# A change to a kernel

A Trainium2 kernel in raw Bass. Each change is traced through the code before it is run; then its result is given, and at the end why.

## The inputs

From the reference program:

~~~python
D_MODEL = 1024
BATCH = 1
SEQ = 512
DEPTH = 1
CHUNK = 64
Q_BLOCK = 128
HEAD_DIM = 64
H_FOX = 8
H_CHK = 8
W_FOX = H_FOX * HEAD_DIM
W_CHK = H_CHK * HEAD_DIM
LEFT_CHUNKS = 8
MAX_REL = 128
N_REL = 2 * MAX_REL + 1
N_BRANCH = 2
D_FF = 4 * D_MODEL
EPS = 1e-6
NEG = -1e30
N_IN = 3 * W_FOX + H_FOX + 3 * W_CHK + N_BRANCH * D_MODEL
SPLITS = tuple(np.cumsum([W_FOX, W_FOX, W_FOX, H_FOX, W_CHK, W_CHK, W_CHK]).tolist())
DEPTH_2 = 2
N_EVEN = (DEPTH_2 + 1) // 2
N_ODD = DEPTH_2 // 2
DN_ALPHA = (2.0 * DEPTH_2) ** 0.25
DN_BETA = (8.0 * DEPTH_2) ** -0.25
LN_EPS = 1e-5
RMS_EPS = 1e-6
GLA_HEADS = 4
GLA_DK = 64
GLA_DV = 128
GLA_GATE_RANK = 16
GLA_TAU = 16.0
GLA_QK = GLA_HEADS * GLA_DK
GLA_V = GLA_HEADS * GLA_DV
GLA_SPLITS = (GLA_QK, GLA_QK, GLA_V, GLA_V, GLA_GATE_RANK)
GLA_IN = sum(GLA_SPLITS)
GLA_OFFSETS = tuple(int(o) for o in np.cumsum(GLA_SPLITS)[:-1])
RW_HEADS = 8
RW_N = 64
RW_W = RW_HEADS * RW_N
RW_DECAY_RANK = 64
RW_A_RANK = 64
RW_GATE_RANK = 160
def setup_inputs(seed=0):
    out = dict(first_inputs(seed))
    for name, value in second_inputs(seed + 1).items():
        if name != "x":
            out[name + "_2"] = value
    return out
def setup_inputs(seed=0):
    import zlib
    import numpy as np
    out = dict(_drawn_inputs(seed))
    spreads = {}
    factors = {'norm1': 7.732,
     'norm2': 3.188,
     'gla_gate_b_2': 7.721,
     'gla_norm_g_2': 8.0,
     'rwkv_w2_2': 2.979,
     'rwkv_a0_2': 8.0,
     'rwkv_k_k_2': 8.0,
     'rwkv_k_a_2': 8.0,
     'rwkv_r_k_2': 3.261,
     'rwkv_ln_g_2': 8.0,
     'rwkv_ln_b_2': 8.0,
     'mla_q_norm_g_2': 8.0,
     'mla_w_q_b_2': 3.131,
     'mla_kv_norm_g_2': 8.0}
    for name, (base, spread) in spreads.items():
        noise = np.random.default_rng([zlib.crc32(name.encode()), seed]).standard_normal(out[name].shape)
        drawn = base * np.exp(spread * noise) if base else spread * noise
        out[name] = __import__('jax').numpy.asarray(drawn.astype(out[name].dtype))
    for name, factor in factors.items():
        out[name] = (out[name] * factor).astype(out[name].dtype)
    return out
~~~

## The kernel

This version passes the check below. Parts that the changes do not touch are left out, as marked.

~~~python
import math
from contextlib import ExitStack
import numpy as np
import concourse.bass as bass
from concourse import mybir
F32 = mybir.dt.float32
F32R = mybir.dt.float32r
BF16 = mybir.dt.bfloat16
I32 = mybir.dt.int32
ACT = mybir.ActivationFunctionType
ALU = mybir.AluOpType
AX = mybir.AxisListType
P = 128
T = 512
D = 1024
KD = D // P
NT = T // P
HD = 64
C32 = 32
NCH = T // C32
# ... lines 21 to 28 left out
    def __init__(self, sem):
        self.sem, self.base = sem, 0
    def at(self, n):
        return self.sem, n + self.base
class Chain:
    def __init__(self, eng, signal, before=0):
        self.eng, self.counter, self.before, self.n = eng, signal, before, 0
# ... lines 36 to 40 left out
    def __init__(self, nc, ctx):
        self.nc, self.ctx, self.counters, self.stage_no = nc, ctx, {}, 0
    def sb(self, ctx, name, shape, dtype=F32, side="left"):
        return ctx.enter_context(self.nc.sbuf_tensor(f"{name}_{self.stage_no}", shape, dtype, side=side))
    def alias(self, name, shape, dtype, at):
        return self.nc.alloc_sbuf_tensor_at(f"{name}_{self.stage_no}", shape, dtype, offset=at)
    def ps(self, ctx, name, shape):
        return ctx.enter_context(self.nc.psum_tensor(f"{name}_{self.stage_no}", shape, F32))
    def sig(self, name):
        if name not in self.counters:
            self.counters[name] = Signal(self.ctx.enter_context(self.nc.semaphore(name)))
        return self.counters[name]
    def ended(self, **counts):
        for name, n in counts.items():
            self.counters[name].base += n
        self.stage_no += 1
# ... lines 57 to 61 left out
    nc, ctx = core.nc, core.ctx
    core.x = core.sb(ctx, "x", [P, KD, T])
    core.ident = core.sb(ctx, "ident", [P, P])
    core.ident16 = core.sb(ctx, "ident16", [P, P], BF16)
    core.ones = core.sb(ctx, "ones", [P, P])
    core.mean_ones = core.sb(ctx, "mean_ones", [P, P])
    core.head_ones = core.sb(ctx, "head_ones", [P, P])
    core.head_ident = core.sb(ctx, "head_ident", [P, HD])
    core.causal_mask = core.sb(ctx, "causal_mask", [P, P], BF16)
    core.chunk_mask = core.sb(ctx, "chunk_mask", [P, P], BF16)
    core.tri = core.sb(ctx, "tri", [P, 3, P])
    core.in_chunk = core.sb(ctx, "in_chunk", [P, CPT, HD])
    core.scan_keep = core.sb(ctx, "scan_keep", [P, T])
    core.pick_pair_head = core.sb(ctx, "pick_pair_head", [P, 4, P])
    core.of_own_chunk = core.sb(ctx, "of_own_chunk", [P, 3, C32])
# ... lines 77 to 87 left out
    places, at = [], 0
# ... lines 89 to 94 left out
    core.places, core.row_tiles = places, -(-at // P)
    core.vec = core.sb(ctx, "vec", [P, core.row_tiles * P])
    core.v = {name: core.vec[:, at:at + n] for name, _, at, n in places}
# ... lines 98 to 136 left out
    core.AH = core.sb(ctx, "act_hi", [P, KD, T], F32R)
    core.AL = core.sb(ctx, "act_lo", [P, KD, T], F32R)
class Span:
    def __init__(self, signal, n):
        self.sem, self.before = signal.sem, signal.base
        signal.base += n
    def at(self, n):
        return self.sem, n + self.before
class Part:
    def __init__(self, g, kt, tiles, pieces, width):
        self.g, self.kt, self.tiles, self.pieces, self.width, self.n = g, kt, tiles, pieces, width, kt * tiles * width
        assert self.n <= KD * P
class Weights:
    LOADS = 3
    def __init__(self, core, ctx):
        self.parts, self.arrivals, self.issued = [], [0] * self.LOADS, 0
        self.raw = [core.sb(ctx, f"w32_{n}", [P, KD * P]) for n in range(self.LOADS)]
        self.landed = [core.sig(f"w_landed{n}") for n in range(self.LOADS)]
        self.hi, self.lo, self.used = core.sig("w_hi_ready"), core.sig("w_lo_ready"), core.sig("w_used")
    def add(self, kt, tiles, pieces, width=P):
# ... lines 157 to 165 left out
        for k0, kt, at, width, src in part.pieces:
# ... lines 167 to 179 left out
    def __init__(self, weights, name, tiles, kt, pieces, group=1):
        self.name, self.tiles, self.kt, self.group = name, tiles, kt, group
        self.parts = [weights.add(kt, min(group, tiles - u), pieces(u)) for u in range(0, tiles, group)]
# ... lines 183 to 189 left out
        last = u % self.group == self.group - 1 or u == self.tiles - 1
        return self.part(u) if k == self.kt - 1 and last else None
    def factors(self, g, s, k):
        (w_hi, w_lo), at = g.split_of(self.part(s.u)), (s.u % self.group * self.kt + k) * P
# ... lines 194 to 196 left out
    def __init__(self, weights, name, kt, pieces, together=1):
        self.name, self.tiles, self.kt, self.group, self.together = name, NT, kt, NT, together
        self.parts = [weights.add(2, 1, pieces(k), T) for k in range(0, kt, 2)]
# ... lines 200 to 210 left out
WHOLE = slice(0, T)
HALVES = (slice(0, T // 2), slice(T // 2, T))
EDGE = 4
class Sub:
    def __init__(self, job, u, cols, group=1):
        self.job, self.u, self.cols, self.group = job, u, cols, group
        self.starts = [job.starts(u, k) if cols.start == 0 else None for k in range(job.kt)]
        self.ends = [job.ends(u, k) if cols.stop == T else None for k in range(job.kt)]
class Gemm:
    BANKS, FEW = 6, 2
    def __init__(self, core, ctx, jobs, norms=(), first_parts=9, slots=5, few_banks=None, bank=None, given=0):
        self.core, self.ctx, self.weights, self.jobs, self.early = core, ctx, core.weights, jobs, first_parts
# ... lines 223 to 226 left out
        self.first, self.end = jobs[0].parts[0].g, jobs[-1].parts[-1].g + 1
        self.subs = []
        tiles = [(j, u) for j in jobs for u in range(j.tiles)]
        starts = {j.name: next(n for n, tile in enumerate(tiles) if tile[0] is j) for j in jobs}
        starts["end"] = len(tiles)
# ... lines 232 to 249 left out
        self.bank = bank or [core.ps(ctx, f"acc{r}", [P, T]) for r in range(self.BANKS)]
        few, before = False, {}
# ... lines 252 to 339 left out
        block = self.ctx.enter_context(self.core.nc.Block())
        @block.sync
        def _(e):
            for hook in hooks:
                hook.sync_first(e)
            w.loads_before(e, self.end + w.LOADS)
        @block.gpsimd
        def _(e):
            for hook in hooks:
                hook.gpsimd_first(e)
            for hook in hooks:
                hook.gpsimd(e)
# ... lines 352 to 411 left out
    def scalar_after(self, e, n):
        return
# ... lines 414 to 429 left out
    def __init__(self, dst, func=None, scale=1.0):
        self.dst, self.func, self.scale = dst, func or ACT.Copy, scale
# ... lines 432 to 448 left out
    def __init__(self, dst, share, shift, first=0):
        self.dst, self.share, self.shift, self.shifted = dst, share, shift, shift.shifted
        self.rest = shift.rest[:, first:first + share.shape[1]]
# ... lines 452 to 462 left out
    def __init__(self, core, ctx, shares, shifted):
        self.shares, self.shifted = shares, shifted
        self.rest = core.sb(ctx, "shift_rest", [P, sum(share.shape[1] for share in shares)])
        self.made = Span(core.sig("shift_made"), 1 + len(shares))
# ... lines 467 to 478 left out
    def __init__(self, core, alpha=1.0, x_ready=always):
        self.x, self.alpha, self.x_ready = core.x, alpha, x_ready
# ... lines 481 to 490 left out
    def __init__(self, r, y, high, low):
        self.r, self.y, self.high, self.low = r, y, high, low
# ... lines 493 to 512 left out
    def __init__(self, gate, y, high, low):
        self.gate, self.y, self.high, self.low = gate, y, high, low
# ... lines 515 to 539 left out
    def __init__(self, gates, y, high, low, gates_ready):
        self.gates, self.y, self.high, self.low, self.gates_ready = gates, y, high, low, gates_ready
# ... lines 542 to 549 left out
        first, second, y = self.gates[:, i, :], self.gates[:, i + KD, :], self.y[:, i % 2, :]
# ... lines 551 to 564 left out
    def __init__(self, core, src, high, low, after=(-1,) * KD):
        self.src, self.high, self.low, self.after = src, high, low, after
        self.hi, self.lo = Span(core.sig("lead_hi"), len(after)), Span(core.sig("lead_lo"), len(after))
    def scalar_after(self, e, n):
        for k, after in enumerate(self.after):
            if after == n:
                e.activation(self.high(k), self.src(k), ACT.Copy).then_inc(self.hi.sem, 1)
    def vector_after(self, e, n):
        for k, after in enumerate(self.after):
# ... lines 574 to 580 left out
    def __init__(self, core, tile, func, after):
        self.tile, self.func, self.after = tile, func, after
        self.done = Span(core.sig("through"), len(after))
    def scalar_after(self, e, n):
        for k, after in enumerate(self.after):
            if after == n:
                e.activation(self.tile(k), self.tile(k), self.func).then_inc(self.done.sem, 1)
# ... lines 588 to 590 left out
    def __init__(self, k, cols, h, after, before):
        self.k, self.cols, self.h, self.after, self.before = k, cols, h, after, before
class Norm(Hook):
    RING, LATE_SQUARES = T * 4, False
    def __init__(self, core, src, n, squares, high=None, low=None, in_place=True, g=None, b=None, eps=0.0, features=D,
                 spans=HALVES, level=(-1, -1), root=(0, 0), scale=(-1, -1), ready=None, readers=(), lane=0, free=None, free_bank=None):
        self.core, self.src, self.n, self.high, self.low, self.in_place = core, src, n, high, low, in_place
        self.g, self.b, self.eps, self.features, self.spans, self.ready = g, b, eps, features, spans, ready
        self.squares, self.level_after, self.root_before = squares, level, root
# ... lines 600 to 632 left out
        bank, at = (self.core.stat_bank[h], T // 2) if self.H == 2 else (self.core.stat_bank[1], 0)
# ... lines 634 to 649 left out
        squares = self.squares_of(q)
# ... lines 651 to 679 left out
        sums, level, at = self.sums_of(h), self.stat_of(h, 0), h * self.quarter
# ... lines 681 to 691 left out
        x, root = self.src(k)[:, self.spans[h]], self.root_of(h)
# ... lines 693 to 746 left out
    def __init__(self, core, mean=(0, 0), centre=(-1, -1), **kinds):
# ... lines 748 to 814 left out
def norm_space(core, ctx, layer_norms=True, at=None, bank=None):
# ... lines 816 to 821 left out
    core.norm_squares = buffer("norm_squares", [P, Norm.RING])
    core.norm_stat = buffer("norm_stat", [P, 2, 3, P])
    if layer_norms:
        core.norm_total = buffer("norm_total", [P, T])
    else:
        core.norm_y = buffer("norm_y", [P, 4, T // 2])
    core.stat_bank = bank or [core.ps(ctx, f"norm_bank{n}", [P, T]) for n in range(2)]
def tile_of(x, at=0):
    return lambda k: x[:, at + k, :]
def operand_of(high, low, at=0):
    return lambda s, k: (high[:, at + k, :], low[:, at + k, :])
def behind(core, gemm, name, before, **kinds):
    tail = gemm.edges[name, "tail"]
# ... lines 835 to 841 left out
    tail, head, a, b, kinds = behind(core, g, name, before, g=g_vec, in_place=in_place, eps=1e-6)
# ... lines 843 to 1090 left out
    def keep(self, e, t):
        e.wait_ge(*self.turned_x.at(t + 1))
        for half in range(2):
            e.tensor_copy(self.core.x[:, 4 * half:4 * half + 4, t * P:(t + 1) * P],
                          self.raw_banks(t)[half][:, :].rearrange("p (k f) -> p k f", f=P)).then_inc(self.kept_x.sem, 1)
# ... lines 1096 to 1276 left out
    def scalar_after(self, e, n):
        if n == self.n + 1:
            e.wait_ge(*self.steps.at(2))
            e.activation(self.mag[:, :], self.mag[:, :], ACT.Exp, scale=-1.0).then_inc(self.exps.sem, 1)
            e.wait_ge(*self.exps.at(1))
            e.activation(self.soft[:, :], self.mag[:, :], ACT.Ln, bias=1.0).then_inc(self.exps.sem, 1)
# ... lines 1283 to 1320 left out
class Rope(Hook):
# ... lines 1322 to 1428 left out
    def scalar_after(self, e, n):
        if n == self.first + self.STEPS + 1:
            e.wait_ge(*self.made.at(self.STEPS + 1))
            e.activation(self.cosine[:, :], self.shifted[:, :], ACT.Sin).then_inc(self.table.sem, 1)
            e.activation(self.sine[:, :], self.angle[:, :], ACT.Sin, scale=self.sign[:, 0:1]).then_inc(self.table.sem, 1)
class RopeFirst(Hook):
    def __init__(self, rope):
        self.rope = rope
# ... lines 1437 to 1439 left out
    def __init__(self, signal, names):
        self.counter, self.names = signal, list(names)
        self.index = {name: n + 1 for n, name in enumerate(self.names)}
        assert len(self.index) == len(self.names)
        self.marked = 0
    def mark(self, instruction, name):
        assert self.names[self.marked] == name, (self.names[self.marked], name)
        self.marked += 1
        instruction.then_inc(self.counter.sem, 1)
    def at(self, name, it=0, ahead=0):
        return self.counter.at(it * len(self.names) + (ahead * len(self.names) + self.index[name]))
# ... lines 1451 to 1453 left out
    def __init__(self, signal, names):
        super().__init__(signal, len(names))
        self.index, self.marked = {name: n + 1 for n, name in enumerate(names)}, 0
    def mark(self, instruction, name):
        self.marked += 1
        assert self.index[name] == self.marked, (name, self.marked)
        instruction.then_inc(self.sem, 1)
    def of(self, name):
        return self.at(self.index[name])
GLA_HEADS, GLA_RANK, GLA_EXP = 4, 16, 40.0
class Gla(Hook):
# ... lines 1465 to 1506 left out
    def gpsimd(self, e):
        e.wait_ge(*self.free)
        e.dma_start(self.w2[:, :], self.weights).then_inc(self.loaded.sem, 16)
# ... lines 1510 to 1534 left out
    def low_rank_gates(self, e):
        e.wait_ge(*self.loaded.at(16))
# ... lines 1537 to 1541 left out
    def turn_keys(self, e, p):
        e.wait_ge(*self.dve.of(f"kx{p}"))
# ... lines 1544 to 1558 left out
    def updates(self, e, t):
        e.wait_ge(*self.values_there)
        for p in range(2):
            e.wait_ge(*self.pool.of(f"kx{p}{t}"))
# ... lines 1563 to 1623 left out
    def decay_sums(self, e, p):
# ... lines 1625 to 1629 left out
        e.wait_ge(*dve.of(f"scan{p}"))
# ... lines 1631 to 1667 left out
    def normalize(self, e, t):
# ... lines 1669 to 1672 left out
        e.wait_ge(*dve.of(f"sum{t}"))
# ... lines 1674 to 1677 left out
        if t:
            e.wait_ge(*self.pe.of(f"Y{t - 1}"))
# ... lines 1680 to 1683 left out
        e.wait_ge(*self.act.of(f"root{t}"))
        dve.mark(e.tensor_tensor(heads(self.y[:, :]), heads(self.y[:, :]), spread(root, P, 2), ALU.mult), f"normed{t}")
    def keep(self, e, t):
        e.wait_ge(*self.pe.of(f"Y{t}"))
# ... lines 1688 to 1726 left out
    def roots(self, e, t):
        act = self.act
        e.wait_ge(*self.pe.of(f"O{t}"))
        if t:
            e.wait_ge(*self.dve.of(f"sum{t - 1}"))
        for j in range(2):
            act.mark(e.activation(self.of_half(self.square[:, :], j), self.bank[4 + j][:, 0:2 * P].rearrange("p (h f) -> p h f", h=2),
                                  ACT.Square), f"square{'ab'[j]}{t}")
# ... lines 1735 to 1745 stand in the diff
        for dst, src in ((self.wa[0:HD, :], w2), (self.wa[HD:P, :], a2), (self.g2[:, :], g2[0:P]),
# ... lines 1747 to 1827 stand in the diff
        ka = [core.sb(c, f"rw_ka{j}", [P, NT, 2, P]) for j in J]
        Ms = [[core.sb(c, f"rw_M{j}{s}", [P, NT, C32]) for s in range(2)] for j in J]
# ... lines 1830 to 1835 left out
        block = c.enter_context(nc.Block())
        def bank_of(name):
            return bank[number[name] % BANKS]
# ... lines 1839 to 1844 left out
        def taker(name):
            s, p = name.split(".")
            if s[:2] == "MT":
# ... lines 1848 to 1857 stand in the diff
            def decays(p):
                e.wait_ge(*dve.of(f"scan.{p}"))
                pool.mark(e.tensor_tensor(cx[:, :], cw[:, :], decay[:, p, :], ALU.subtract), f"cx.{p}")
            def keys(p):
                e.wait_ge(*dve.of(f"kx.{p}"))
                e.wait_ge(*act.of(f"En.{p}"))
                if p >= 2:
                    e.wait_ge(*pe.of(f"TV.{p - 2}"))
                pool.mark(e.tensor_tensor(kh[p % 2][:, :], k2, En[:, :], ALU.mult), f"kh.{p}")
            def decayed(p):
                e.wait_ge(*dve.of(f"Q.{p}"))
# ... lines 1869 to 1871 left out
                for ch in range(CPT):
                    first = 0 if ch else 1
                    g = of_chunks(G, p, ch).rearrange("p (t k) -> p t k", k=HD)[:, first:, :]
                    e.wait_ge(*dve.of(f"G{ch}.{p}"))
                    last = e.tensor_tensor(g, g, spread(last_w[:, p, CPT * first + ch - 1:NCH - 1:CPT], HD, 2), ALU.mult)
                pool.mark(last, f"G_decayed.{p}")
            def step(pair):
                if pair(2) is not None:
                    decays(pair(2))
# ... lines 1881 to 1886 stand in the diff
            def free(name):
                n = number[name]
                if n >= BANKS:
                    e.wait_ge(*taker(fills[n - BANKS]))
            def fill(name, emit, *needs):
                free(name)
                for need in needs:
                    e.wait_ge(*need)
                pe.mark(emit(bank_of(name)), name)
            def fill_both(s, p, tiles, out, lhsT, rhs):
                for j in J:
                    free(f"{s}{j}.{p}")
                for t in tiles:
                    for j in J:
                        rows, cols = slice(HD * j, HD * j + HD), slice(t * P, (t + 1) * P)
# ... lines 1902 to 1904 left out
            def over_chunks(lhsT, rhs, width):
                def emit(b):
                    for t in range(NT):
                        for ch in range(CPT):
                            rows = slice(C32 * ch, C32 * ch + C32)
# ... lines 1910 to 1913 left out
            def sums_of_chunks(s, p, *products):
                for ch in range(CPT):
                    free(f"{s}{ch}.{p}")
                for t in range(NT):
                    for n, (lhsT, rhs) in enumerate(products):
                        for ch in range(CPT):
                            rows, b = slice(C32 * ch, C32 * ch + C32), bank_of(f"{s}{ch}.{p}")
# ... lines 1921 to 1925 left out
            def turn(src):
                def emit(b):
                    for t in range(NT):
                        last = e.transpose(b[:, t * P:(t + 1) * P], src[:, t * P:(t + 1) * P], core.ident[:, :])
                    return last
                return emit
            def norm_sums(p):
                if p:
                    e.wait_ge(*dve.of(f"BONUS.{p - 1}"))
                e.wait_ge(*act.of(f"sq.{p}"))
# ... lines 1936 to 1939 left out
            def norm_roots(p):
                e.wait_ge(*act.of(f"root.{p}"))
                for t in range(NT):
                    last = e.matmul(ready_bank[:, t * P:(t + 1) * P], core.pick_pair_head[:, t, :], norm[:, 2, :],
                                    start=True, stop=True)
                pe.mark(last, f"ROOT.{p}")
# ... lines 1946 to 1951 stand in the diff
                    free(f"MT{j}.{p}")
                a, b = ar[p % 2][:, 0, :], bh[p % 2]
                for t in range(NT):
                    for n, (left, right) in enumerate(((a, b), (b, a))):
                        for ch in range(CPT):
                            cols = slice(t * P + C32 * ch, t * P + C32 * ch + C32)
                            for j in J:
                                rows, out = slice(HD * j, HD * j + HD), bank_of(f"MT{j}.{p}")[C32 * ch:C32 * ch + C32, :]
# ... lines 1960 to 1963 left out
            def level(p, power):
                for j in J:
# ... lines 1966 to 1970 left out
                    both = TX[power.bit_length() % 2 ^ 1]
# ... lines 1972 to 1991 left out
            def begin(p):
                fill(f"TA.{p}", turn(ar[p % 2][:, 0, :]))
                fill(f"TB.{p}", turn(bh[p % 2]))
                e.wait_ge(*dve.of(f"rh.{p}"))
                score_both("BA", p, bh[p % 2])
                e.wait_ge(*pool.of(f"kh.{p}"))
                score_both("KAa", p, kh[p % 2])
            def keys(p):
                score_both("KAb", p, kh[p % 2])
                fill(f"TK.{p}", turn(kh[p % 2]))
                fill(f"TV.{p}", turn(rw[:, 8 + p, :]))
            def values(p):
                e.wait_ge(*act.of(f"TV.{p}"))
                for j in J:
                    def emit(b):
                        for t in range(NT):
                            last = e.matmul(b[:, t * HD:(t + 1) * HD], ka[j][:, t, 0, :], tok_v[:, t, HD * j:HD * j + HD],
                                            start=True, stop=True)
                        return last
# ... lines 2011 to 2029 left out
            def outputs(p):
                def emit(b):
# ... lines 2032 to 2039 left out
            def step(pair):
                tail, chain, ahead = pair(0), pair(1), pair(2)
# ... lines 2042 to 2051 left out
                if ahead is not None:
                    norm_sums(ahead)
                if tail is not None:
                    values(tail)
# ... lines 2056 to 2061 stand in the diff
                if tail is not None:
                    queries(tail)
                if ahead is not None:
                    norm_roots(ahead)
# ... lines 2066 to 2070 left out
                    additions(tail)
                if ahead is not None:
# ... lines 2073 to 2095 stand in the diff
                dve.mark(e.reciprocal(norm[:, 1, :], norm[:, 0, :]), f"inverse.{p}")
            def keys(p):
                e.wait_ge(*pe.of(f"ROOT.{p}"))
                dve.mark(tt(kk, kk, ready_bank[:, :], ALU.mult), f"kk.{p}")
                e.wait_ge(*act.of(f"Ex.{p}"))
                e.wait_ge(*dve.of(f"kk.{p}"))
# ... lines 2102 to 2105 left out
                e.wait_ge(*act.of(f"En.{p}"))
                e.wait_ge(*dve.of(f"bb.{p}"))
                dve.mark(tt(bh[p % 2][:, :], kk, En[:, :], ALU.mult), f"bh.{p}")
            def queries(p):
# ... lines 2110 to 2112 left out
                e.wait_ge(*pe.of(f"BONUS.{p}"))
                dve.mark(tt(o[:, o_at + p, :], ready_bank[:, :], rw[:, 8 + p, :], ALU.mult), f"BONUS.{p}")
            def matrices(p):
                for j in J:
                    TX = TXs[p % 2][j]
# ... lines 2118 to 2120 left out
                for j in J:
                    TX = TXs[p % 2][j]
                    e.wait_ge(*dve.of(f"T{j}.{p}"))
                    dve.mark(tt(TX[1][:, :, 1, :], TX[0][:, :, 0, :], spread(ident, NT), ALU.add), f"X1{j}.{p}")
            def squares(p):
                for j in J:
                    e.wait_ge(*pe.of(f"T2{j}.{p}"))
                    dve.mark(e.tensor_copy(TXs[p % 2][j][1][:, :, 0, :], own(f"T2{j}.{p}")[:, :, 0, :]), f"T2{j}.{p}")
# ... lines 2129 to 2153 left out
            def keep_queries(p):
                e.wait_ge(*pe.of(f"Q.{p}"))
# ... lines 2156 to 2163 left out
            def step(pair):
                tail, chain, ahead = pair(0), pair(1), pair(2)
# ... lines 2166 to 2170 left out
                if chain is not None:
                    squares(chain)
# ... lines 2173 to 2186 stand in the diff
                if tail is not None:
                    keep_queries(tail)
                if ahead is not None:
                    keys(ahead)
                if tail is not None:
                    keep_transitions(tail)
                if chain is not None:
# ... lines 2194 to 2199 stand in the diff
            def keep(name, dst, src):
                e.wait_ge(*pe.of(name))
                act.mark(e.activation(dst, src, ACT.Copy), name)
            def powers(p, power, dst):
# ... lines 2204 to 2209 stand in the diff
                e.wait_ge(*dve.of(f"kk0.{p}"))
                act.mark(e.activation(t_sq[:, :], kk, ACT.Square), f"sq.{p}")
            def exponentials(p):
                if p:
# ... lines 2214 to 2223 stand in the diff
            def begin(p):
                e.wait_ge(*pe.of(f"TA.{p}"))
                e.activation(av[0][:, :, 0:HD], tiles4(f"TA.{p}")[:, :, 0:HD], ACT.Copy)
                keep(f"TA.{p}", av[1][:, :, 0:HD], tiles4(f"TA.{p}")[:, :, HD:P])
                keep(f"TB.{p}", tok_b[:, :, :], tiles4(f"TB.{p}"))
            def keys(p):
                keep(f"TK.{p}", tok_k[:, :, :], tiles4(f"TK.{p}"))
                keep(f"TV.{p}", tok_v[:, :, :], tiles4(f"TV.{p}"))
# ... lines 2232 to 2241 left out
            def step(pair):
                tail, chain, ahead = pair(0), pair(1), pair(2)
# ... lines 2244 to 2255 left out
                if ahead is not None:
                    exponentials(ahead)
# ... lines 2258 to 2263 stand in the diff
                if ahead is not None:
# ... lines 2265 to 2270 stand in the diff
    J, PAIRS4, HALVES = range(2), 4, range(2)
    pairs = range(PAIRS4)
    dve_names = ([f"S{h}_{n}" for n in range(1, NCH - 1) for h in HALVES] + [f"y{p}" for p in pairs] +
                 [f"yc{p}" for p in pairs] + ["var", "inverse"] + [f"{s}{p}" for p in pairs for s in ("yg", "yb")] +
                 [f"out{p}" for p in pairs])
    pe_names = ([f"S{h}_{n}" for n in range(1, NCH - 1) for h in HALVES] + ["Y"] + [f"mu{p}" for p in pairs] +
                ["var"] + [f"root{p}" for p in pairs])
    with ExitStack() as c:
        squares = core.sb(c, "rws_squares", [P, PAIRS4, T])
# ... lines 2280 to 2285 left out
        block = c.enter_context(nc.Block())
# ... lines 2287 to 2291 left out
        def _(e):
            for n in range(1, NCH):
                for half in HALVES:
                    if n > 1:
                        e.wait_ge(*dve.at(f"S{half}_{n - 1}"))
                    if n < NCH - 1:
                        for i in range(2):
                            for j in J:
                                rows = slice(HD * j, HD * j + HD)
# ... lines 2301 to 2314 left out
            for p in pairs:
                e.wait_ge(*act.at(f"sq{p}"))
# ... lines 2317 to 2319 left out
            e.wait_ge(*act.at("root"))
# ... lines 2321 to 2323 left out
        def _(e):
# ... lines 2325 to 2329 left out
            e.wait_ge(*pe.at("Y"))
# ... lines 2331 to 2340 left out
            for p in pairs:
                e.wait_ge(*pe.at(f"root{p}"))
# ... lines 2343 to 2351 left out
        def _(e):
# ... lines 2353 to 2355 left out
            e.wait_ge(*dve.at("inverse"))
            act.mark(e.activation(stat[:, 2, :], stat[:, 1, :], ACT.Sqrt), "root")
    core.ended(rws_dve=len(dve_names), rws_pe=len(pe_names), rws_act=PAIRS4 + 1)
def output_stage(core, src, out):
    nc = core.nc
    with ExitStack() as c:
# ... lines 2362 to 2377 left out
        def _(e):
            for n, (t, h) in enumerate(halves):
# ... lines 2380 to 2382 left out
                e.activation(rows[:, t % 2, h * T:(h + 1) * T], bank[n % 4][:, :], ACT.Copy).then_inc(copied.sem, 1)
        @block.sync
        def _(e):
            for t in range(NT):
# ... lines 2387 to 2389 left out
                e.dma_start(out_v[t], rows[:, t % 2, :]).then_inc(stored.sem, 16)
            e.wait_ge(*stored.at(16 * NT))
    core.ended(out_turned=2 * NT, out_copied=2 * NT, out_stored=16 * NT)
MLA_H, MLA_Q, MLA_KV, ROPE = 16, 768, 256, 32
# ... lines 2394 to 2506 left out
def mix_and_ffn(core, ctx, A, o, o_at, wide, wide_at):
# ... lines 2508 to 2534 left out
        J[f"down{c}"].bind(operand_of(hid_hi, hid_lo), hidden_ready(J[f"up{c}"]), Residual(core))
# ... lines 2536 to 2542 stand in the diff
    J["glr"].bind(act, normed, Keep(tile_of(wide, 15)))
    J["gla_qk"].bind(act, normed, Keep(tile_of(wide, 8)))
    J["gla_v"].bind(act, always, Keep(tile_of(v)))
    J["gla_gate"].bind(act, always, Keep(tile_of(gate)))
# ... lines 2547 to 2554 left out
    there = lambda name, u: g.act_of(g.last_sub(J[name], u))
# ... lines 2556 to 2561 stand in the diff
class SwigluFfn:
    def __init__(self, core, ctx, layer, o, hid_hi, hid_lo):
# ... lines 2564 to 2691 left out
def first_block(core, A, scratch, o, o_at):
    with ExitStack() as c:
# ... lines 2694 to 2696 left out
        with ExitStack() as p:
            first_attentions(core, p, A, scratch, o, o_at, wide, wide_at)
        with ExitStack() as p:
            mix_and_ffn(core, p, A, o, o_at, wide, wide_at)
def recurrence(core, o):
# ... lines 2702 to 2711 stand in the diff
    recurrence(core, o)
    with ExitStack() as p:
# ... lines 2714 to 2717 left out
def transformer_program(nc, A, out):
    with ExitStack() as ctx:
        core = Core(nc, ctx)
        scratch = nc.dram_tensor("rel_scratch", (8, EXTENDED), F32, kind="Internal").ap()
# ... lines 2722 to 2724 left out
        o, o_at = core.sb(ctx, "o", [P, KD, T]), nc.sbuf_base - KD * T * 4
# ... lines 2726 to 2744 left out
~~~

## The check

Each version is built for the chip and then run in the instruction-level simulator with its race detector on. The run must end, and the outputs must be finite and agree with the reference within bounds. A version can fail by a data race, a semaphore race, a deadlock, NaN or inf, wrong values, a read of memory that it has not written, or a refusal by the build. The simulator fills memory that was never written with NaN and refuses most reads of bytes that still belong to an earlier tile.

## Change 1, to the kernel above

~~~diff
--- before.py
+++ after.py
@@ -1735,11 +1735,16 @@
         e.wait_ge(*self.dve.of(f"inverse{t}"))
         act.mark(e.activation(self.stat[:, t, 3, :], self.stat[:, t, 2, :], ACT.Sqrt), f"root{t}")
 class LowRank(Hook):
-    def __init__(self, core, A, at):
+    def __init__(self, core, ctx, A, at):
+        self.core, self.end = core, at + 3 * T * 4
+        self.warm, self.warmed = core.sb(ctx, "rw_warm", [P, 1]), Span(core.sig("rwp_warmed"), 1)
         self.wa, self.g2 = (core.alias(s, [P, T], F32, at + n * T * 4) for n, s in enumerate(("rw_wa", "rw_g2")))
         self.g2_tail = core.alias("rw_g2_tail", [32, T], F32, at + 2 * T * 4)
         self.sources = A["rwkv_w2_2"][0], A["rwkv_a2_2"][0], A["rwkv_g2_2"][0]
         self.loaded = Span(core.sig("rwp_loaded"), 64)
+    def scalar_after(self, e, n):
+        if n == self.last - 1:
+            e.activation(self.warm[:, :], self.core.ones[:, 0:1], ACT.Tanh).then_inc(self.warmed.sem, 1)
     def gpsimd(self, e):
         w2, a2, g2 = self.sources
         e.wait_ge(*self.free)
@@ -1747,81 +1752,46 @@
                          (self.g2_tail[:, :], g2[P:P + 32])):
             e.dma_start(dst, src).then_inc(self.loaded.sem, 16)
 RW_DECAY, RW_GN_EPS = 0.6065306597126334, 64e-5
-def rwkv_prepare_stage(core, rw, decay, rate, gate):
-    nc = core.nc
-    pairs = range(4)
-    dve_names = [f"decay{p}" for p in pairs]
-    act_names = ["tanh", "low_a", "sig13", "sig14"] + [f"{s}{p}" for p in pairs for s in ("w", "a", "g")]
-    pe_names = [f"{s}{p}" for p in pairs for s in ("W", "A", "G")]
-    with ExitStack() as c:
-        wa, g2, g2_tail, loaded = core.low_rank.wa, core.low_rank.g2, core.low_rank.g2_tail, core.low_rank.loaded
-        low = core.sb(c, "low_rank", [P, 3, T])
-        bank = [core.ps(c, f"rwp_bank{n}", [P, T]) for n in range(6)]
-        dve, act, pe = (Results(core.sig(f"rwp_{s}"), n) for s, n in
-                        (("dve", dve_names), ("act", act_names), ("pe", pe_names)))
-        block = c.enter_context(nc.Block())
-        @block.vector
-        def _(e):
-            for p in pairs:
-                e.wait_ge(*act.at(f"w{p}"))
-                dve.mark(e.tensor_scalar(decay[:, p, :], decay[:, p, :], -RW_DECAY, None, ALU.mult), f"decay{p}")
-        @block.scalar
-        def _(e):
-            act.mark(e.activation(low[0:HD, 0, :], rw[0:HD, 12, :], ACT.Tanh), "tanh")
-            act.mark(e.activation(low[HD:P, 0, :], rw[HD:P, 12, :], ACT.Copy), "low_a")
-            act.mark(e.activation(low[:, 1, :], rw[:, 13, :], ACT.Sigmoid), "sig13")
-            act.mark(e.activation(low[0:32, 2, :], rw[96:P, 14, :], ACT.Sigmoid), "sig14")
-            for p in pairs:
-                b = 3 * (p % 2)
-                e.wait_ge(*pe.at(f"W{p}"))
-                act.mark(e.activation(decay[:, p, :], bank[b][:, :], ACT.Sigmoid, bias=core.v["w0"][:, p:p + 1]), f"w{p}")
-                e.wait_ge(*pe.at(f"A{p}"))
-                act.mark(e.activation(rate[:, p, :], bank[b + 1][:, :], ACT.Sigmoid, bias=core.v["a0"][:, p:p + 1]), f"a{p}")
-                e.wait_ge(*pe.at(f"G{p}"))
-                act.mark(e.activation(gate[:, p, :], bank[b + 2][:, :], ACT.Copy), f"g{p}")
-        @block.tensor
-        def _(e):
-            e.wait_ge(*loaded.at(64))
-            e.wait_ge(*act.at("sig14"))
-            for p in pairs:
-                cols, b = slice(p * P, (p + 1) * P), 3 * (p % 2)
-                if p >= 2:
-                    e.wait_ge(*act.at(f"g{p - 2}"))
-                pe.mark(e.matmul(bank[b][:, :], wa[0:HD, cols], low[0:HD, 0, :], start=True, stop=True), f"W{p}")
-                pe.mark(e.matmul(bank[b + 1][:, :], wa[HD:P, cols], low[HD:P, 0, :], start=True, stop=True), f"A{p}")
-                e.matmul(bank[b + 2][:, :], g2[:, cols], low[:, 1, :], start=True, stop=False)
-                pe.mark(e.matmul(bank[b + 2][:, :], g2_tail[:, cols], low[0:32, 2, :], start=False, stop=True), f"G{p}")
-    core.ended(rwp_dve=len(dve_names), rwp_act=len(act_names), rwp_pe=len(pe_names))
-def rwkv_chunks_stage(core, rw, decay, rate, o, o_at, G, F):
+def rwkv_chunks_stage(core, rw, decay, rate, gate, o, o_at, G, F):
     nc = core.nc
     J, PAIRS4 = range(2), 4
     both = lambda *names: [f"{s}{j}" for j in J for s in names]
     each = lambda s: [f"{s}{ch}" for ch in range(CPT)]
-    def in_order(*pieces):
-        return [f"{name}.{n + ahead}" for n in range(-2, PAIRS4) for ahead, names in pieces if 0 <= n + ahead < PAIRS4
-                for name in names]
+    def in_order(*pieces, first=(), second=()):
+        steps = [[f"{name}.{n + ahead}" for ahead, names in pieces if 0 <= n + ahead < PAIRS4 for name in names]
+                 for n in range(-1, PAIRS4)]
+        return list(first) + steps[0] + list(second) + sum(steps[1:], [])
+    low_of = lambda *pairs: [f"{s}.{p}" for p in pairs for s in ("LW", "LA")]
     pe_names = in_order((1, ["MT0", "MT1"]), (0, ["TA", "TB"] + both("BA") + both("KAa")), (1, both("M2", "T2")),
                         (0, both("KAb") + ["TK", "TV"]), (1, both("M4", "TX4")), (2, ["NORM"]), (0, both("AV")),
-                        (1, both("M8", "TX8")), (0, both("P")), (1, both("M16", "X8")), (0, ["Q"]), (2, ["ROOT"]),
-                        (0, each("G")), (1, both("X16")), (0, each("F")), (2, ["BONUS"]), (0, ["Y"]))
+                        (1, both("M8", "TX8")), (0, ["LG"] + both("P")), (1, both("M16", "X8")), (0, ["Q"]), (2, ["ROOT"]),
+                        (0, each("G")), (1, both("X16")), (0, each("F")), (2, ["BONUS"]), (0, ["Y"]),
+                        first=low_of(0, 1) + ["NORM.0", "ROOT.0", "BONUS.0"], second=low_of(2, 3))
     dve_names = in_order((1, both("M", "T") + both("X1")), (0, both("BA") + both("KAa")), (1, both("T2")), (0, both("KAb")),
                          (2, ["kk0", "t"]), (1, both("T4", "X2")), (2, ["kx", "scan"]), (1, both("T8", "X4")),
                          (2, ["last", "NORM", "inverse"]), (1, both("X8")), (0, ["Q"]), (2, ["kk", "ah", "bb", "bh"]),
-                         (0, each("G")), (1, both("X16")), (2, ["rk", "rh", "BONUS"]))
+                         (0, each("G")), (1, both("X16")), (2, ["rk", "rh", "BONUS"]),
+                         first=["low_a"] + [f"{s}.0" for s in ("kk0", "NORM", "inverse", "scan", "t", "kx", "last", "kk", "ah",
+                                                               "bb", "bh", "rk", "rh", "BONUS")])
     act_names = in_order((0, ["TA", "TB"]), (1, both("M2")), (0, ["TK", "TV"]), (2, ["sq"]), (1, both("M4")), (0, both("AV")),
-                         (2, ["Ew", "En", "Ex"]), (1, both("M8")), (0, both("P")), (1, both("M16")), (2, ["root"]),
-                         (0, each("F") + ["Y"]))
-    pool_names = in_order((2, ["cx", "kh"]), (0, ["q_decayed", "G_decayed"]))
+                         (2, ["Ew", "En", "Ex"]), (1, both("M8")), (0, ["LG"] + both("P")), (1, both("M16")), (2, ["root"]),
+                         (0, each("F") + ["Y"]),
+                         first=["tanh", "sq.0"] + low_of(0, 1) + [f"{s}.0" for s in ("root", "Ew", "En", "Ex")],
+                         second=["sig13", "sig14"] + low_of(2, 3))
+    pool_names = in_order((2, ["cx", "kh"]), (0, ["q_decayed", "G_decayed"]), first=["cx.0", "kh.0"])
     fills = [name for name in pe_names if name.split(".")[0] not in ("NORM", "ROOT", "BONUS")]
     number = {name: n for n, name in enumerate(fills)}
     BANKS = 7
     with ExitStack() as c:
         cw, cx, En, Ew, t_sq = (core.sb(c, f"rw_{s}", [P, T]) for s in ("cw", "cx", "En", "Ew", "sq"))
-        kk, k2 = rw[:, 12, :], rw[:, 13, :]
+        kk, k2 = (core.sb(c, f"rw_{s}", [P, T])[:, :] for s in ("kk", "k2"))
+        low = core.sb(c, "rw_low", [P, 3, T])
+        wa, g2, g2_tail, loaded = core.low_rank.wa, core.low_rank.g2, core.low_rank.g2_tail, core.low_rank.loaded
         bh, kh = ([core.sb(c, f"rw_{s}{n}", [P, T]) for n in range(2)] for s in ("bh", "kh"))
         ar = [core.sb(c, f"rw_ar{n}", [P, 2, T]) for n in range(2)]
         norm = core.sb(c, "rw_norm", [P, 3, P])
         last_w = core.sb(c, "rw_last_w", [P, PAIRS4, NCH])
+        core.sb(c, "rw_low_rank_gap", [P, (core.low_rank.end - core.nc.sbuf_base) // 4])
         tok_b, tok_k, tok_v = (core.sb(c, f"rw_tok_{s}", [P, NT, P]) for s in "bkv")
         av = [core.sb(c, f"rw_av{j}", [P, NT, P]) for j in J]
         ba = [core.sb(c, f"rw_ba{j}", [P, NT, P]) for j in J]
@@ -1848,10 +1818,10 @@
                 return dve.of(f"T{s[2:]}.{p}")
             if s[:2] == "TX":
                 return dve.of(f"X{int(s[2]) // 2}{s[3:]}.{p}")
-            by_act = s[0] in "MFPY" or s[:2] in ("TA", "TB", "TK", "TV", "AV")
+            by_act = s[0] in "LMFPY" or s[:2] in ("TA", "TB", "TK", "TV", "AV")
             return (act if by_act else dve).of(name)
         def over_steps(step):
-            for n in range(-2, PAIRS4):
+            for n in range(-1, PAIRS4):
                 step(lambda ahead: n + ahead if 0 <= n + ahead < PAIRS4 else None)
         @block.gpsimd
         def _(e):
@@ -1881,6 +1851,8 @@
                     keys(pair(2))
                 if pair(0) is not None:
                     decayed(pair(0))
+            decays(0)
+            keys(0)
             over_steps(step)
         @block.tensor
         def _(e):
@@ -1946,6 +1918,16 @@
             def bonus_sums(p):
                 e.wait_ge(*dve.of(f"rk.{p}"))
                 pe.mark(e.matmul(ready_bank[:, :], core.head_ones[:, :], t_sq[:, :], start=True, stop=True), f"BONUS.{p}")
+            def rates(p):
+                for s, rows in (("LW", slice(0, HD)), ("LA", slice(HD, P))):
+                    fill(f"{s}.{p}", lambda b: e.matmul(b[:, :], wa[rows, p * P:(p + 1) * P], low[rows, 0, :],
+                                                        start=True, stop=True))
+            def gates(p):
+                cols = slice(p * P, (p + 1) * P)
+                def emit(b):
+                    e.matmul(b[:, :], g2[:, cols], low[:, 1, :], start=True, stop=False)
+                    return e.matmul(b[:, :], g2_tail[:, cols], low[0:32, 2, :], start=False, stop=True)
+                fill(f"LG.{p}", emit, act.of("sig14"))
             def chunk_products(p):
                 e.wait_ge(*dve.of(f"bh.{p}"))
                 for j in J:
@@ -2056,6 +2038,7 @@
                 if chain is not None:
                     level(chain, 4)
                 if tail is not None:
+                    gates(tail)
                     solve(tail)
                 if chain is not None:
                     level(chain, 8)
@@ -2073,23 +2056,39 @@
                     bonus_sums(ahead)
                 if tail is not None:
                     outputs(tail)
+                else:
+                    rates(2)
+                    rates(3)
+            e.wait_ge(*loaded.at(64))
+            e.wait_ge(*act.of("tanh"))
+            e.wait_ge(*dve.of("low_a"))
+            rates(0)
+            rates(1)
+            norm_sums(0)
+            norm_roots(0)
+            bonus_sums(0)
             over_steps(step)
         @block.vector
         def _(e):
             tt, ts, stt = e.tensor_tensor, e.tensor_scalar, e.scalar_tensor_tensor
             mask_T, mask_M, ident = (core.of_own_chunk[:, n, :] for n in range(3))
-            def key_products(p):
+            def keys_alone(p):
                 dve.mark(ts(kk, rw[:, 4 + p, :], core.v["k_k"][:, p:p + 1], None, ALU.mult), f"kk0.{p}")
+            def key_rates(p):
+                e.wait_ge(*act.of(f"LA.{p}"))
                 if p:
                     e.wait_ge(*pool.of(f"kh.{p - 1}"))
                 dve.mark(ts(k2, rate[:, p, :], -1.0, core.v["k_a"][:, p:p + 1], ALU.add, ALU.mult), f"t.{p}")
-            def decays(p):
+            def key_products(p):
                 e.wait_ge(*dve.of(f"t.{p}"))
                 dve.mark(stt(out=k2, in0=k2, scalar=1.0, in1=rw[:, 4 + p, :], op0=ALU.add, op1=ALU.mult), f"kx.{p}")
+            def decays(p):
+                e.wait_ge(*act.of(f"LW.{p}"))
                 dve.mark(e.tensor_tensor_scan(cw[:, :], core.scan_keep[:, :], decay[:, p, :], 0.0, ALU.mult, ALU.add), f"scan.{p}")
-            def key_norm(p):
+            def last_decays(p):
                 e.wait_ge(*act.of(f"Ew.{p}"))
                 dve.mark(e.tensor_copy(last_w[:, p, :], Ew[:, C32 - 1:T:C32]), f"last.{p}")
+            def key_norm(p):
                 e.wait_ge(*pe.of(f"NORM.{p}"))
                 dve.mark(ts(norm[:, 0, :], ready_bank[:, 0:P], 1e-24, None, ALU.max), f"NORM.{p}")
                 e.wait_ge(*dve.of(f"NORM.{p}"))
@@ -2173,14 +2172,17 @@
                 if tail is not None:
                     key_masks(tail, 1)
                 if ahead is not None:
-                    key_products(ahead)
+                    keys_alone(ahead)
+                    key_rates(ahead)
                 if chain is not None:
                     level(chain, 2)
                 if ahead is not None:
+                    key_products(ahead)
                     decays(ahead)
                 if chain is not None:
                     level(chain, 4)
                 if ahead is not None:
+                    last_decays(ahead)
                     key_norm(ahead)
                 if chain is not None:
                     last_levels(chain, 8)
@@ -2194,6 +2196,15 @@
                     last_levels(chain, 16)
                 if ahead is not None:
                     queries(ahead)
+            dve.mark(e.tensor_copy(low[HD:P, 0, :], rw[HD:P, 12, :]), "low_a")
+            keys_alone(0)
+            key_norm(0)
+            decays(0)
+            key_rates(0)
+            key_products(0)
+            last_decays(0)
+            keys(0)
+            queries(0)
             over_steps(step)
         @block.scalar
         def _(e):
@@ -2204,6 +2215,11 @@
                 for j in J:
                     name = f"M{power}{j}.{p}"
                     keep(name, Ms[j][dst][:, :, :], own(name)[:, :, 0, :])
+            def rates(p):
+                for s, dst, bias in (("LW", decay, "w0"), ("LA", rate, "a0")):
+                    e.wait_ge(*pe.of(f"{s}.{p}"))
+                    act.mark(e.activation(dst[:, p, :], bank_of(f"{s}.{p}")[:, :], ACT.Sigmoid, bias=core.v[bias][:, p:p + 1]),
+                             f"{s}.{p}")
             def squares(p):
                 if p:
                     e.wait_ge(*pe.of(f"BONUS.{p - 1}"))
@@ -2214,10 +2230,10 @@
                     e.wait_ge(*dve.of(f"rh.{p - 1}"))
                     e.wait_ge(*pool.of(f"kh.{p - 1}"))
                 e.wait_ge(*dve.of(f"scan.{p}"))
-                act.mark(e.activation(Ew[:, :], cw[:, :], ACT.Exp), f"Ew.{p}")
-                act.mark(e.activation(En[:, :], cw[:, :], ACT.Exp, scale=-1.0), f"En.{p}")
+                act.mark(e.activation(Ew[:, :], cw[:, :], ACT.Exp, scale=-RW_DECAY), f"Ew.{p}")
+                act.mark(e.activation(En[:, :], cw[:, :], ACT.Exp, scale=RW_DECAY), f"En.{p}")
                 e.wait_ge(*pool.of(f"cx.{p}"))
-                act.mark(e.activation(cx[:, :], cx[:, :], ACT.Exp), f"Ex.{p}")
+                act.mark(e.activation(cx[:, :], cx[:, :], ACT.Exp, scale=-RW_DECAY), f"Ex.{p}")
             def root(p):
                 e.wait_ge(*dve.of(f"inverse.{p}"))
                 act.mark(e.activation(norm[:, 2, :], norm[:, 1, :], ACT.Sqrt), f"root.{p}")
@@ -2258,6 +2274,7 @@
                 if chain is not None:
                     powers(chain, 8, 1)
                 if tail is not None:
+                    keep(f"LG.{tail}", gate[:, tail, :], bank_of(f"LG.{tail}")[:, :])
                     solutions(tail)
                 if chain is not None:
                     powers(chain, 16, 0)
@@ -2265,6 +2282,17 @@
                     root(ahead)
                 if tail is not None:
                     finish(tail)
+                else:
+                    act.mark(e.activation(low[:, 1, :], rw[:, 13, :], ACT.Sigmoid), "sig13")
+                    act.mark(e.activation(low[0:32, 2, :], rw[96:P, 14, :], ACT.Sigmoid), "sig14")
+                    rates(2)
+                    rates(3)
+            act.mark(e.activation(low[0:HD, 0, :], rw[0:HD, 12, :], ACT.Tanh), "tanh")
+            squares(0)
+            rates(0)
+            rates(1)
+            root(0)
+            exponentials(0)
             over_steps(step)
 def rwkv_states_stage(core, y, q, bonus, gate, G, S, g, b):
     nc = core.nc
@@ -2536,7 +2564,7 @@
     v = core.alias("gla_v", [P, NT, T], F32, hid_at + 5 * 2 * T * 4)
     gate_at = nc.sbuf_base
     gate = core.sb(ctx, "gla_gate", [P, NT, T])
-    core.low_rank = LowRank(core, A, gate_at)
+    core.low_rank = LowRank(core, ctx, A, gate_at)
     shift = Shift(core, ctx, (core.v["mu"], core.v["mu_tail"]), core.alias("shifted", [P, 2, T], F32, tmp_at + 2 * T * 4))
     def normed(e, s, k):
         final.wait(e, s, k)
@@ -2556,6 +2584,7 @@
     gla = Gla(core, ctx, A, g.start_of(J["gla_v"]), (hid_at, tmp_at, o_at + 4 * T * 4, wide_at + 12 * T * 4),
               (tile_of(wide, 8), tile_of(wide, 10), wide[:, 15, :], v, gate, o), bank[2:8])
     gla.ready(g.dve_of(g.last_sub(J["branch"], 2 * KD - 1)), final, there("glr", 0), there("gla_qk", 3), there("gla_v", NT - 1), there("gla_gate", NT - 1))
+    core.low_rank.last = len(g.subs) - 1
     core.low_rank.free = gla.dve.of(f"yb{NT - 1}")
     g.run(lead, sigmoids, norm2, final, shift, gla, core.low_rank)
     core.stage_no += 1
@@ -2702,10 +2731,9 @@
     rw = core.wide
     with ExitStack() as r:
         decay, rate, gate = (core.sb(r, f"rw_{s}", [P, 4, T]) for s in ("decay", "rate", "gate"))
-        rwkv_prepare_stage(core, rw, decay, rate, gate)
         G = [rw[:, 8:12, :], core.sb(r, "rw_G_second", [P, 4, T])]
         F = [rw[:, 4:8, :], rate]
-        rwkv_chunks_stage(core, rw, decay, rate, o, 4, G, F)
+        rwkv_chunks_stage(core, rw, decay, rate, gate, o, 4, G, F)
         rwkv_states_stage(core, rw[:, 0:4, :], decay, o[:, 4:8, :], gate, G, F, core.v["rln_g"], core.v["rln_b"])
     core.free_wide.close()
 def second_block(core, A, o):
~~~

### Trace

1. Hunks in order.
- `LowRank`: takes `ctx`; adds `end`, the `[P,1]` buffer `rw_warm`, the Span `rwp_warmed`, and a Tanh in `scalar_after`.
- `rwkv_prepare_stage` is deleted with its six banks and `rwp_dve/act/pe`.
- `rwkv_chunks_stage`: name lists are rebuilt with `first` and `second`; the loop starts at -1; `kk` and `k2` become own buffers; `low` and a gap buffer are added.
- `taker`: "L" is taken by ScalarE.
- Pool: `decays(0)`, `keys(0)` come first.
- PE: `rates`, `gates`, prologue.
- DVE: helpers split, prologue, `low_a`.
- ACT: `rates`, scaled Exp, `LG` copies, prologue, `sig13` and `sig14`.
- Callers: `low_rank.last`, arguments.

2. Do marks match names? `mark` asserts `self.index[name] == self.marked`.
- PE prologue code: LW.0, LA.0, LW.1, LA.1, NORM.0, ROOT.0, BONUS.0, equal to `first`.
- ACT: tanh, sq.0, LW/LA 0 and 1, root.0, Ew, En, Ex. Equal.
- DVE: low_a, kk0, NORM, inverse, scan, t, kx, last, then kk to bh, then rk, rh, BONUS. Equal.
- Pool: cx.0, kh.0. Equal.
- In the steps, DVE does kk0,t / level 2 / kx,scan / level 4 / last,NORM,inverse, as listed.
- `second` follows step n=-1, the only step with tail None, where the `else` branches run: sig13, sig14, LW/LA 2 and 3. LG sits just before P on both PE and ACT. All match.

3. Does the prologue deadlock? PE waits for loaded 64, `tanh` and `low_a`; the latter two are the first instructions of ACT and DVE. ACT `sq.0` waits for `kk0.0`, issued by DVE right after `low_a`. PE fills LW.0..LA.1 in banks 0..3 (no `free` wait below 7), then NORM.0 after sq.0. DVE gets NORM.0, then inverse.0. ACT has drained four rates by then and does root.0. DVE scan.0 needs LW.0, t.0 needs LA.0; both come before root.0. ACT Ew.0 and En.0 need scan.0, Ex.0 needs Pool cx.0, which needs scan.0. DVE last.0 waits for Ew.0, kk.0 for ROOT.0. No cycle.

4. Do the extra fills break the seven-bank ring? Step -1 has numbers MT 4,5; M2/T2 6..9; M4/TX4 10..13; M8/TX8 14..17; M16/X8 18..21; X16 22,23; LW.2..LA.3 24..27. Number 7 (T20.0) waits for LW.0 on ACT, done. Number 17 waits for M40.0 on ACT, which comes after sq.1, and DVE kk0.1 is before T4. Number 21 waits for M80.0, behind Ex.1; that needs scan.1, whose own wait is for LW.1. Number 24 waits for TX81.0 (DVE X41). Step 0 starts with 28 waiting for X81.0, 30 for X161.0, 31 (TB.0) for LW.2 on ACT. All are earlier.

5. Middle step, positions: MT 1,2; TA..KAa 3..8; M2/T2 9..12; KAb,TK,TV 13..16; M4/TX4 17..20; AV 21,22; M8/TX8 23..26; LG 27; P 28,29; M16/X8 30..33; Q 34; G 35..38; X16 39,40; F 41..44; Y 45. LG waits for TX41 (DVE X21), Q for LG, G0 for P0, G3 for X80 (DVE X80, before DVE's Q), F1 for G0, Y for G3. DVE reaches G0 after `keys(ahead)`, which needs ROOT, issued on PE before G. DVE rk and BONUS come after X16, so the BONUS matmul before Y is fed. The next step's MT0 waits for X160. Last step: 25 fills, LG waits for KAa1, G3 for LG, Y for G1. Everything waited for has its own PE source earlier. Could DVE t.2 in step 0 starve? LA.2 is issued at the end of PE's step -1 and read at the end of ACT's. Closed.

6. Is a rate bank released correctly? `taker("LW.0")` skips the MT and TX branches and finds "L", giving `act.of("LW.0")`, marked by the sigmoid that reads the bank. The lines between those branches are left out.

7. Can `kk` or `k2` clobber live data? The old places were `rw` tiles 12 and 13. Now tile 13 and partitions 96..127 of tile 14 are read only at the end of step -1. In the new code kk0.0 writes an own buffer, so the late `sig13` still sees the original; the move is what makes this safe. G uses tiles 8..11 and F tiles 4..7.

8. Cross-engine hazards on `decay`, `rate` and `cx`. Pool reads `decay[:, p, :]` after scan.p, and DVE had waited for LW.p. Query results later reuse `decay` (the states stage receives it as q); Q.p comes after Ex.p, hence after cx.p. Pool rewrites `cx` for p=1 after scan.1, which on DVE follows ah.0 and bb.0; a later DVE wait on the bb.0 count lies between. DVE rewrites `cw` at scan.1 after it waited for Ex.0, behind Ew.0, En.0 and cx.0. F2 and F3 write `rate` for pair p in its tail, after t.p. Closed.

9. Same-engine reads on DVE, since the Trainium skill's VectorE page says its drain does not make a read after write safe. kx waits for t.p. kk.0 reads kk0.0's bytes; ROOT.0 implies sq.0 implies kk0.0. last.0 reads ACT output with its wait. `dve.of("bb.p")` is a count above kx. `ready_bank` passes NORM to ROOT through inverse and root, and BONUS.0 is followed by the wait on `dve.of("BONUS.0")` in `norm_sums(1)`. Closed.

10. Numbers. Before, decay was sigmoid times -0.60653, summed and exponentiated. Now the scan sums sigmoids and ACT scales. The scan is linear with a mask, so Ew, Ex and En keep their meaning; En's exponent is at most 32 × 0.607 = 19.4, finite. scan_keep is untouched.

11. Operands. `gates` opens with `start=True` and continues with `start=False` in the same bank with nothing between, so the accumulation group is whole. LW and LA use row tiles 0 and 64 but different banks; the PSUM page of the Trainium skill warns only about different row tiles in one bank. `low_a` is a partition-aligned DVE copy. `sig14` keeps the old operands, 32 partitions from 96 to 0, on ACT. PE needs sig13 too: sig14's count follows it.

12. Are the weights preserved? They lie at `gate_at`..`gate_at`+6144 and are now read until LG.3. The gap runs from `sbuf_base` to `low_rank.end`, so tok, av, ba and ka start above. What stands before the gap: 24576 + 8192 + 10240 + 4096 + 6144 + 8192 + 8192 + 1536 + 256 = 71424 bytes from recurrence's base. If that passes `gate_at`, the last buffers overlap `wa`. The allocations under `gate_at` are left out, except that they include a hidden area of at least 28672 bytes (`gla_v` ends there) and a temporary one. The sum cannot be formed, nor can the total space. This stays the open risk.

13. Warm Tanh: it reads `core.ones`, writes a buffer nobody reads, and increments a semaphore nobody waits on. `last` is set before `g.run`, so the attribute exists. The weights' DMA completes against `loaded.at(64)`, awaited by PE, their only reader. Dropping one `ended` shifts `stage_no` by one; the printed names stay distinct.

14. Weighing: order, ring, hazards and arithmetic all close. The riskiest new access is the late read of `g2` beside the new buffers, closed for the upper buffers by `core.sb(c, "rw_low_rank_gap", ...)` and open below only through unseen sizes. No fault follows from the printed lines, so the forecast is that the version passes.

Verdict before the run: it passes the check (chance of passing: 80 in 100).

### Result

The version passed the check. It also gave the right result on a Trainium2 chip.

## Why change 1 passed

A near version read memory that it had not written, or went out of bounds:

~~~text
RuntimeError: Attempt to read data for sbuf tensor rw_g2_1_3237 (id: 79) accessed memory that's potentially conflicting with
  - rw_tok_v_2 (line 44, 
~~~

From that version to this one:

~~~diff
--- before.py
+++ after.py
@@ -1736,9 +1736,14 @@
         act.mark(e.activation(self.stat[:, t, 3, :], self.stat[:, t, 2, :], ACT.Sqrt), f"root{t}")
 class LowRank(Hook):
-    def __init__(self, core, A, at):
+    def __init__(self, core, ctx, A, at):
+        self.core, self.end = core, at + 3 * T * 4
+        self.warm, self.warmed = core.sb(ctx, "rw_warm", [P, 1]), Span(core.sig("rwp_warmed"), 1)
         self.wa, self.g2 = (core.alias(s, [P, T], F32, at + n * T * 4) for n, s in enumerate(("rw_wa", "rw_g2")))
         self.g2_tail = core.alias("rw_g2_tail", [32, T], F32, at + 2 * T * 4)
         self.sources = A["rwkv_w2_2"][0], A["rwkv_a2_2"][0], A["rwkv_g2_2"][0]
         self.loaded = Span(core.sig("rwp_loaded"), 64)
+    def scalar_after(self, e, n):
+        if n == self.last - 1:
+            e.activation(self.warm[:, :], self.core.ones[:, 0:1], ACT.Tanh).then_inc(self.warmed.sem, 1)
     def gpsimd(self, e):
         w2, a2, g2 = self.sources
@@ -1787,4 +1792,5 @@
         norm = core.sb(c, "rw_norm", [P, 3, P])
         last_w = core.sb(c, "rw_last_w", [P, PAIRS4, NCH])
+        core.sb(c, "rw_low_rank_gap", [P, (core.low_rank.end - core.nc.sbuf_base) // 4])
         tok_b, tok_k, tok_v = (core.sb(c, f"rw_tok_{s}", [P, NT, P]) for s in "bkv")
         av = [core.sb(c, f"rw_av{j}", [P, NT, P]) for j in J]
@@ -2559,5 +2565,5 @@
     gate_at = nc.sbuf_base
     gate = core.sb(ctx, "gla_gate", [P, NT, T])
-    core.low_rank = LowRank(core, A, gate_at)
+    core.low_rank = LowRank(core, ctx, A, gate_at)
     shift = Shift(core, ctx, (core.v["mu"], core.v["mu_tail"]), core.alias("shifted", [P, 2, T], F32, tmp_at + 2 * T * 4))
     def normed(e, s, k):
@@ -2579,4 +2585,5 @@
               (tile_of(wide, 8), tile_of(wide, 10), wide[:, 15, :], v, gate, o), bank[2:8])
     gla.ready(g.dve_of(g.last_sub(J["branch"], 2 * KD - 1)), final, there("glr", 0), there("gla_qk", 3), there("gla_v", NT - 1), there("gla_gate", NT - 1))
+    core.low_rank.last = len(g.subs) - 1
     core.low_rank.free = gla.dve.of(f"yb{NT - 1}")
     g.run(lead, sigmoids, norm2, final, shift, gla, core.low_rank)
~~~

The easiest place to break is the lifetime of the low-rank weights. The removed stage had finished with `wa`, `g2` and `g2_tail` before the chunk buffers were in use. Now `gates` reads `g2[:, cols]` inside every tail step, after `fill(f"TV.{p}", ...)`, whose copy ScalarE writes to `tok_v`. The three aliases cover 3 × 2048 = 6144 bytes from `gate_at`, and the allocator does not reserve them in this stage. The line that protects them is `core.sb(c, "rw_low_rank_gap", [P, (core.low_rank.end - core.nc.sbuf_base) // 4])`, with `self.end` set to `at + 3 * T * 4`: `tok_b` and everything after it start at or above `end`.

The near version lacks both lines, and its message names a read of `rw_g2` conflicting with `rw_tok_v`. The rule comes from the message and the code: bytes under an alias must not be written through another buffer while they are still read. The warm Tanh in the same edit writes only `rw_warm`, so it is not the cure.

If buffers are packed without padding, that overlap puts the end of `last_w` less than 4096 bytes below `gate_at`. The buffers before the gap therefore clear the weights. The near version's effect on a chip is not run.

The trace in hindsight. The forecast was right. Step 12 decided it: it named the late weight reads and the gap line, and step 14 ranked them as the riskiest access. Two details are false, though neither changes the forecast. Step 7 credits `kk0.0` with keeping tile 13 intact for `sig13`, but the old `kk` was tile 12. Tile 13 was `k2`, written by `t.p` and `kx.p`, so it is the move of `k2` that protects `sig13`. Step 6 says that lines between the branches of `taker` are left out, but the kernel and the diff together print all of its lines. Recounted: the buffers before the gap do total 71424 bytes, the weights 6144, a middle step has 45 fills and the last 25, and the releases named in steps 4 and 5 agree.

Step 12 left two doubts open because allocations are not printed: whether the lower buffers reach `gate_at`, and whether the total fits. The pass settles the second, and the near message settles the first: it places the boundary just below `gate_at`. Step 8 rested on partly hidden reads in `keys` and the query code; the pass is consistent with it.

To carry over. When a stage merge makes reads of an unreserved alias later, list every buffer allocated during the longer lifetime and check that a placed gap or reservation covers the alias up to its end.
